# The second layer norm and the tail of the MLP, reworked as a pipeline over the Vector, Scalar and Pool engines and the output stores

A Trainium2 kernel in raw Bass, reviewed for correctness before it was run.

## The reference

~~~python
import jax, jax.numpy as jnp
from jax import lax
import numpy as np
D_MODEL = 1024
BATCH = 1
SEQ = 1024
DEPTH = 1
HEAD_DIM = 64
NSA_HEADS = 8
NSA_KV = 2
SWA_HEADS = 8
SWA_KV = 2
SWA_WINDOW = 128
NSA_CMP_LEN = 32
NSA_CMP_STRIDE = 16
NSA_CMP_HIDDEN = 4 * HEAD_DIM
NSA_SEL_LEN = 64
NSA_TOP_N = 16
NSA_WINDOW = 512
BLOCK_Q = 128
SEL_Q_BLOCK = 64
D_FF = 4 * D_MODEL
LN_EPS = 1e-5
NEG_INF = -1e30
FORCE_SCORE = 1e9
NSA_Q = NSA_HEADS * HEAD_DIM
NSA_KVW = NSA_KV * HEAD_DIM
SWA_Q = SWA_HEADS * HEAD_DIM
SWA_KVW = SWA_KV * HEAD_DIM
IN_SIZES = (NSA_Q, NSA_KVW, NSA_KVW, NSA_KVW, NSA_KVW, NSA_KVW, NSA_KVW, 3 * NSA_HEADS, SWA_Q, SWA_KVW, SWA_KVW, D_MODEL, D_MODEL)
IN_COLS = sum(IN_SIZES)
kernel_name = "nsa_swa_sink_hybrid_deepnorm"
def split_offsets():
    offs, acc = [], 0
    for s in IN_SIZES[:-1]:
        acc += s
        offs.append(acc)
    return offs
def layer_norm(x, g, b):
    xf = x.astype(jnp.float32)
    mu = jnp.mean(xf, -1, keepdims=True)
    var = jnp.mean(jnp.square(xf - mu), -1, keepdims=True)
    y = (xf - mu) * lax.rsqrt(var + LN_EPS)
    return (y * g.astype(jnp.float32) + b.astype(jnp.float32)).astype(x.dtype)
def alibi_slopes(n):
    return jnp.exp2(-8.0 * jnp.arange(1, n + 1, dtype=jnp.float32) / n)
def banded_attention(q, k, v, slopes, window, sinks=None):
    B, S, H, dh = q.shape
    G = k.shape[2]
    R = H // G
    nb = S // BLOCK_Q
    nprev = window // BLOCK_Q
    pad = nprev * BLOCK_Q
    def band(z):
        zp = jnp.pad(z, ((0, 0), (pad, 0), (0, 0), (0, 0))).reshape(B, nb + nprev, BLOCK_Q, G, dh)
        return jnp.concatenate([zp[:, i:i + nb] for i in range(nprev + 1)], axis=2)
    kb, vb = band(k), band(v)
    qb = q.reshape(B, nb, BLOCK_Q, G, R, dh)
    scores = jnp.einsum('bnqgrd,bnkgd->bgrnqk', qb, kb).astype(jnp.float32) * (dh ** -0.5)
    blk = jnp.arange(nb)[:, None] * BLOCK_Q
    t = blk + jnp.arange(BLOCK_Q)[None, :]
    s = blk - pad + jnp.arange((nprev + 1) * BLOCK_Q)[None, :]
    dist = t[:, :, None] - s[:, None, :]
    valid = (dist >= 0) & (dist < window) & (s[:, None, :] >= 0)
    scores = scores - slopes.reshape(G, R, 1, 1, 1) * dist
    scores = jnp.where(valid, scores, NEG_INF)
    if sinks is not None:
        sink = jnp.broadcast_to(sinks.astype(jnp.float32).reshape(1, G, R, 1, 1, 1), scores.shape[:-1] + (1,))
        probs = jax.nn.softmax(jnp.concatenate([scores, sink], -1), -1)[..., :-1]
    else:
        probs = jax.nn.softmax(scores, -1)
    out = jnp.einsum('bgrnqk,bnkgd->bnqgrd', probs.astype(v.dtype), vb)
    return out.reshape(B, S, G, R, dh)
def compress_blocks(blocks, pos, w1, w2):
    h = jax.nn.gelu(jnp.einsum('bclgd,ldf->bcgf', blocks + pos[:, None, :], w1))
    return jnp.einsum('bcgf,fd->bcgd', h, w2)
def selection_overlap(n_c, n_sel):
    ci = jnp.arange(n_c)[:, None] * NSA_CMP_STRIDE
    sj = jnp.arange(n_sel)[None, :] * NSA_SEL_LEN
    ov = jnp.minimum(ci + NSA_CMP_LEN, sj + NSA_SEL_LEN) - jnp.maximum(ci, sj)
    return jnp.clip(ov, 0, None).astype(jnp.float32) / NSA_CMP_LEN
def selected_attention(q, k, v, sel, slopes):
    B, S, G, R, dh = q.shape
    k_top = sel.shape[-1]
    nq = S // SEL_Q_BLOCK
    n_keys = k_top * NSA_SEL_LEN
    k_t = k.transpose(0, 2, 1, 3)
    v_t = v.transpose(0, 2, 1, 3)
    bi = jnp.arange(B)[:, None, None]
    gi = jnp.arange(G)[None, :, None]
    offs = jnp.arange(NSA_SEL_LEN)
    scale = dh ** -0.5
    def one_block(args):
        qb, ib, tb = args
        pos = (ib[..., None] * NSA_SEL_LEN + offs).reshape(B, G, -1)
        kg = k_t[bi, gi, pos].reshape(B, G, SEL_Q_BLOCK, n_keys, dh)
        vg = v_t[bi, gi, pos].reshape(B, G, SEL_Q_BLOCK, n_keys, dh)
        sc = jnp.einsum('bqgrd,bgqnd->bgrqn', qb, kg).astype(jnp.float32) * scale
        dist = tb[:, None] - pos.reshape(B, G, 1, SEL_Q_BLOCK, n_keys)
        sc = sc - slopes.reshape(1, G, R, 1, 1) * dist
        p = jax.nn.softmax(jnp.where(dist >= 0, sc, NEG_INF), -1)
        return jnp.einsum('bgrqn,bgqnd->bqgrd', p.astype(vg.dtype), vg)
    qs = q.reshape(B, nq, SEL_Q_BLOCK, G, R, dh).transpose(1, 0, 2, 3, 4, 5)
    ids = sel.reshape(B, G, nq, SEL_Q_BLOCK, k_top).transpose(2, 0, 1, 3, 4)
    ts = jnp.arange(S).reshape(nq, SEL_Q_BLOCK)
    out = lax.map(one_block, (qs, ids, ts))
    return out.transpose(1, 0, 2, 3, 4, 5).reshape(B, S, G, R, dh)
def nsa_attention(q, kc, vc, ks, vs, kw, vw, gates, slopes, pos_k, w1k, w2k, pos_v, w1v, w2v):
    B, S, G, R, dh = q.shape
    scale = dh ** -0.5
    n_c = (S - NSA_CMP_LEN) // NSA_CMP_STRIDE + 1
    n_sel = S // NSA_SEL_LEN
    k_top = min(NSA_TOP_N, n_sel)
    t = jnp.arange(S)
    idx = jnp.arange(n_c)[:, None] * NSA_CMP_STRIDE + jnp.arange(NSA_CMP_LEN)[None, :]
    k_cmp = compress_blocks(kc[:, idx], pos_k, w1k, w2k)
    v_cmp = compress_blocks(vc[:, idx], pos_v, w1v, w2v)
    sc = jnp.einsum('bsgrd,bcgd->bgrsc', q, k_cmp).astype(jnp.float32) * scale
    blk_end = jnp.arange(n_c) * NSA_CMP_STRIDE + NSA_CMP_LEN - 1
    c_valid = blk_end[None, :] <= t[:, None]
    has_block = (t >= NSA_CMP_LEN - 1).astype(jnp.float32)[:, None]
    p_cmp = jax.nn.softmax(jnp.where(c_valid, sc, NEG_INF), -1) * has_block
    o_cmp = jnp.einsum('bgrsc,bcgd->bsgrd', p_cmp.astype(v_cmp.dtype), v_cmp)
    imp = jnp.einsum('bgrsc,cj->bgsj', p_cmp, selection_overlap(n_c, n_sel))
    j = jnp.arange(n_sel)[None, :]
    cur = (t // NSA_SEL_LEN)[:, None]
    forced = (j == 0) | (j == cur) | (j == cur - 1)
    causal = j * NSA_SEL_LEN <= t[:, None]
    imp = jnp.where(forced, FORCE_SCORE, jnp.where(causal, imp, -FORCE_SCORE))
    _, sel = lax.top_k(imp, k_top)
    o_slc = selected_attention(q, ks, vs, sel, slopes)
    o_win = banded_attention(q.reshape(B, S, G * R, dh), kw, vw, slopes, NSA_WINDOW)
    g = jax.nn.sigmoid(gates.astype(jnp.float32)).astype(q.dtype).reshape(B, S, G, R, 3)
    return g[..., 0:1] * o_cmp + g[..., 1:2] * o_slc + g[..., 2:3] * o_win
def hybrid_mixer(u, w_in, pos_k, w1k, w2k, pos_v, w1v, w2v, sinks, w_branch_a, w_branch_b, w_out):
    B, S, _ = u.shape
    q_a, kc, vc, ks, vs, kw, vw, g_a, q_b, k_b, v_b, gate_a, gate_b = jnp.split(u @ w_in, split_offsets(), axis=-1)
    def heads(z, n):
        return z.reshape(B, S, n, HEAD_DIM)
    slopes = alibi_slopes(SWA_HEADS + NSA_HEADS)
    o_a = nsa_attention(q_a.reshape(B, S, NSA_KV, NSA_HEADS // NSA_KV, HEAD_DIM),
                        heads(kc, NSA_KV), heads(vc, NSA_KV), heads(ks, NSA_KV), heads(vs, NSA_KV),
                        heads(kw, NSA_KV), heads(vw, NSA_KV), g_a, slopes[SWA_HEADS:],
                        pos_k, w1k, w2k, pos_v, w1v, w2v)
    o_b = banded_attention(heads(q_b, SWA_HEADS), heads(k_b, SWA_KV), heads(v_b, SWA_KV),
                           slopes[:SWA_HEADS], SWA_WINDOW, sinks)
    y_a = o_a.reshape(B, S, NSA_Q) @ w_branch_a
    y_b = o_b.reshape(B, S, SWA_Q) @ w_branch_b
    merged = jax.nn.sigmoid(gate_a) * y_a + jax.nn.sigmoid(gate_b) * y_b
    return merged @ w_out
def setup_inputs(seed: int = 0) -> dict:
    key = jax.random.key(seed)
    ks = jax.random.split(key, 18)
    beta = (8.0 * DEPTH) ** -0.25
    def nrm(k, shape, scale):
        return jax.random.normal(k, shape, jnp.float32) * scale
    return {
        "x": nrm(ks[0], (BATCH, SEQ, D_MODEL), 1.0),
        "w_in": nrm(ks[1], (DEPTH, D_MODEL, IN_COLS), D_MODEL ** -0.5),
        "cmp_pos_k": nrm(ks[2], (DEPTH, NSA_CMP_LEN, HEAD_DIM), 0.02),
        "cmp_w1_k": nrm(ks[3], (DEPTH, NSA_CMP_LEN, HEAD_DIM, NSA_CMP_HIDDEN), (NSA_CMP_LEN * HEAD_DIM) ** -0.5),
        "cmp_w2_k": nrm(ks[4], (DEPTH, NSA_CMP_HIDDEN, HEAD_DIM), NSA_CMP_HIDDEN ** -0.5),
        "cmp_pos_v": nrm(ks[5], (DEPTH, NSA_CMP_LEN, HEAD_DIM), 0.02),
        "cmp_w1_v": nrm(ks[6], (DEPTH, NSA_CMP_LEN, HEAD_DIM, NSA_CMP_HIDDEN), (NSA_CMP_LEN * HEAD_DIM) ** -0.5),
        "cmp_w2_v": nrm(ks[7], (DEPTH, NSA_CMP_HIDDEN, HEAD_DIM), NSA_CMP_HIDDEN ** -0.5),
        "sink_logits": nrm(ks[8], (DEPTH, SWA_HEADS), 0.5),
        "w_branch_a": nrm(ks[9], (DEPTH, NSA_Q, D_MODEL), beta * NSA_Q ** -0.5),
        "w_branch_b": nrm(ks[10], (DEPTH, SWA_Q, D_MODEL), beta * SWA_Q ** -0.5),
        "w_out": nrm(ks[11], (DEPTH, D_MODEL, D_MODEL), beta * D_MODEL ** -0.5),
        "ln1_g": 1.0 + nrm(ks[12], (DEPTH, D_MODEL), 0.02),
        "ln1_b": nrm(ks[13], (DEPTH, D_MODEL), 0.02),
        "w_up": nrm(ks[14], (DEPTH, D_MODEL, D_FF), D_MODEL ** -0.5),
        "w_down": nrm(ks[15], (DEPTH, D_FF, D_MODEL), beta * D_FF ** -0.5),
        "ln2_g": 1.0 + nrm(ks[16], (DEPTH, D_MODEL), 0.02),
        "ln2_b": nrm(ks[17], (DEPTH, D_MODEL), 0.02),
    }
def reference(x, w_in, cmp_pos_k, cmp_w1_k, cmp_w2_k, cmp_pos_v, cmp_w1_v, cmp_w2_v, sink_logits,
              w_branch_a, w_branch_b, w_out, ln1_g, ln1_b, w_up, w_down, ln2_g, ln2_b):
    alpha = (2.0 * DEPTH) ** 0.25
    h = x
    for l in range(DEPTH):
        mix = hybrid_mixer(h, w_in[l], cmp_pos_k[l], cmp_w1_k[l], cmp_w2_k[l], cmp_pos_v[l], cmp_w1_v[l],
                           cmp_w2_v[l], sink_logits[l], w_branch_a[l], w_branch_b[l], w_out[l])
        h = layer_norm(alpha * h + mix, ln1_g[l], ln1_b[l])
        ff = jnp.square(jax.nn.relu(h @ w_up[l])) @ w_down[l]
        h = layer_norm(alpha * h + ff, ln2_g[l], ln2_b[l])
    return h
_drawn_inputs = setup_inputs
def setup_inputs(seed=0):
    import zlib
    import numpy as np
    out = dict(_drawn_inputs(seed))
    spreads = {}
    factors = {'cmp_pos_k': 8.0,
     'cmp_w1_k': 8.0,
     'cmp_w2_k': 7.933,
     'cmp_pos_v': 8.0,
     'cmp_w1_v': 3.642,
     'sink_logits': 8.0,
     'ln1_g': 2.774,
     'ln2_g': 8.172,
     'ln2_b': 8.219,
     'ln1_b': 6.667}
    for name, (base, spread) in spreads.items():
        noise = np.random.default_rng([zlib.crc32(name.encode()), seed]).standard_normal(out[name].shape)
        drawn = base * np.exp(spread * noise) if base else spread * noise
        out[name] = __import__('jax').numpy.asarray(drawn.astype(out[name].dtype))
    for name, factor in factors.items():
        out[name] = (out[name] * factor).astype(out[name].dtype)
    return out
~~~

## The kernel before

This version passed the check below.

Parts that the change does not touch are left out, as marked.

~~~python
from contextlib import ExitStack
import numpy as np
import concourse.bass as bass
from concourse import mybir
F32 = mybir.dt.float32
F32R = mybir.dt.float32r
ALU = mybir.AluOpType
ACT = mybir.ActivationFunctionType
P = 128
SEQ = 1024
D_MODEL = 1024
HEAD_DIM = 64
HEADS = 8
KV = 2
R = HEADS // KV
CMP_LEN = 32
CMP_STRIDE = 16
CMP_HIDDEN = 4 * HEAD_DIM
SWA_WINDOW = 128
NSA_WINDOW = 512
D_FF = 4 * D_MODEL
LN_EPS = 1e-5
MASKED = 2.0 ** 100
ALPHA = 2.0 ** 0.25
QB = SEQ // P
KT = D_MODEL // P
HALF = 512
CB = 64
CT = CMP_LEN * HEAD_DIM // P
BRANCHES = 3
CHUNK = 2
CHUNKS = D_FF // (CHUNK * P)
KVW = KV * HEAD_DIM
COL_QA = 0
COL_KC = HEADS * HEAD_DIM
COL_VC = COL_KC + KVW
COL_KS = COL_VC + KVW
COL_VS = COL_KS + KVW
COL_KW = COL_VS + KVW
COL_VW = COL_KW + KVW
COL_GA = COL_VW + KVW
COL_QB = COL_GA + BRANCHES * HEADS
COL_KB = COL_QB + HEADS * HEAD_DIM
COL_VB = COL_KB + KVW
COL_GATE_A = COL_VB + KVW
COL_GATE_B = COL_GATE_A + D_MODEL
SLOPES = [2.0 ** (-8.0 * (i + 1) / (2 * HEADS)) for i in range(2 * HEADS)]
PT_RING = 4
HANDOVER = 0.15
GELU_IN = (2.0 / np.pi) ** 0.5
def at_least(engine, sem, count):
    if not (isinstance(count, int) and count <= 0):
        engine.wait_ge(sem, count)
def attention_units():
    units, step, part, seg, block = [], 0, 0, 0, 0
# ... lines 56 to 91 left out
def attention_orders(units, q_free, score_free, block_free):
# ... lines 93 to 111 left out
    def needs(kind, u, i, n):
        return {"stage_high": {"scores": q_free[min(n, len(q_free) - 1)]}, "stage_low": {"stage_high": n + 1},
# ... lines 114 to 117 left out
                "sums": {"exp": n + 1}, "scale": {"sums": n + 1},
                "turn": {"scale": u["part0"] + len(u["parts"]), "low": n - 2}, "high": {"turn": n + 1, "weigh": n + 1 - PT_RING},
                "low": {"high": n + 1}, "weigh": {"low": n + 1, "out": u["step"]},
                "out_low": {"weigh": u["block0"] + len(u["blocks"]), "out": n}, "out": {"out_low": n + 1}}[kind]
    free = dict.fromkeys(engines, 0.0)
    orders = {engine: [] for engine in engines}
    while any(len(ends[kind]) < len(work[kind]) for kind in work):
        ready = []
        for engine, kinds in engines.items():
            for rank, kind in enumerate(kinds):
# ... lines 128 to 130 left out
                need = needs(kind, *work[kind][n], n)
                if all(len(ends[k]) >= count for k, count in need.items()):
                    start = max([free[engine]] + [ends[k][count - 1] + HANDOVER for k, count in need.items() if count > 0])
                    ready.append((start, rank, engine, kind, n))
        start, _, engine, kind, n = min(ready)
# ... lines 136 to 140 left out
def layer(nc, x, w_in, pos_k, w1_k, w2_k, pos_v, w1_v, w2_v, sinks, w_branch_a, w_branch_b, w_out,
# ... lines 142 to 147 left out
    def sem(name):
        return ctx.enter_context(nc.semaphore(name))
    ident = sb("ident", 0, [P, P])
    sink_row = sb("sink_row", 0.5625, [P, HEADS])
    sink_neg = sb("sink_neg", 0.59375, [P, HEADS])
    eps = sb("eps", 0.625, [P, 1])
    bn = sb("bn", 0.75, [P, 2, 2, 6])
    mv = sb("mv", 0.875, [P, 2, 2])
# ... lines 156 to 161 left out
    merged = sb("merged", 2, [P, KT, SEQ])
    uh = [sb(f"uh{i}", 2 + 16 * i, [P, CHUNK, SEQ], F32R) for i in range(2)]
    ul = [sb(f"ul{i}", 10 + 16 * i, [P, CHUNK, SEQ], F32R) for i in range(2)]
    w_raw = [sb(f"w_raw{i}", 34 + 4 * i, [P, KT, P]) for i in range(2)]
    w_hi = [sb(f"w_hi{i}", 42 + 4 * i, [P, KT, P], F32R) for i in range(2)]
# ... lines 167 to 203 left out
    sg_b = sb("sg_b", 190, [P, SEQ])
    acc = sb("acc", 122, [P, QB, D_MODEL])
    mst_hi = [sb(f"mst_hi{i}", 154 + 4 * i, [P, KT, P], F32R) for i in range(2)]
    mst_lo = [sb(f"mst_lo{i}", 162 + 4 * i, [P, KT, P], F32R) for i in range(2)]
    relu = [sb(f"relu{i}", 154 + 4 * i, [P, SEQ]) for i in range(2)]
    usq = [sb(f"usq{i}", 162 + 4 * i, [P, SEQ]) for i in range(2)]
    row_raw = [sb(f"row_raw{i}", 170 + 4 * i, [P, D_MODEL]) for i in range(2)]
    ln_g = sb("ln_g", 178, [P, D_MODEL])
    ln_b = sb("ln_b", 182, [P, D_MODEL])
    wd_hi = [sb(f"wd_hi{i}", 186 + 4 * i, [P, D_MODEL], F32R) for i in range(2)]
    x_raw = [sb(f"x_raw{i}", 194 + 4 * i, [P, D_MODEL]) for i in range(2)]
    g_in = sb("g_in", 194, [P, 2 * 2 * P])
    g_t = sb("g_t", 196, [P, 2 * 2 * P])
    g_u = sb("g_u", 198, [P, 2 * 2 * P])
    g_out = sb("g_out", 200, [P, 2, 2, KV, CB])
    vT = sb("vT", 194, [P, SEQ])
    gaT = sb("gaT", 198, [P, SEQ])
    wb_raw = sb("wb_raw", 194, [P, KT, P])
    wb_hi = sb("wb_hi", 198, [P, KT, P], F32R)
    wd_lo = [sb(f"wd_lo{i}", 194 + 4 * i, [P, D_MODEL], F32R) for i in range(2)]
    k_hi["cmp"] = sb("k_hi_cmp", 202, [P, KV, CB], F32R)
    k_lo["cmp"] = sb("k_lo_cmp", 202.5, [P, KV, CB], F32R)
    v_hl["cmp"] = sb("v_hl_cmp", 203, [P, 1, KV, 2 * HEAD_DIM], F32R)
    gate = sb("gate", 204, [P, QB, BRANCHES * HEADS])
    wb_lo = sb("wb_lo", 202, [P, KT, P], F32R)
    ps = ctx.enter_context(nc.psum_tensor("ps", [P, 8, HALF], F32))
    def wide(bank):
        return ps[:, bank:bank + 2, :].rearrange("p a b -> p (a b)")
    def score_row(part):
        b = score_bank[part]
        return ps[:, b:min(b + 2, SCORE_BANKS), :].rearrange("p a b -> p (a b)")
    def tiles(bank):
        return ps[:, bank:bank + 2, :].rearrange("p a (b c) -> p (a b) c", c=P)
    TURN, OUT_BANK = (4, 5, 6), 7
    HIDDEN_BANK, SMALL_BANK = 6, 7
    Y_A, Y_B = 4, 6
    const_ready = sem("const_ready")
    masks_ready = sem("masks_ready")
    pool_step = sem("pool_step")
    small_in = sem("small_in")
    sinks_in = sem("sinks_in")
    cmp_w_in = sem("cmp_w_in")
    x_in = [sem(f"x_in{i}") for i in range(2)]
    x_turned = [sem(f"x_turned{i}") for i in range(2)]
    xh_ready = [sem(f"xh_ready{i}") for i in range(2)]
    xl_ready = [sem(f"xl_ready{i}") for i in range(2)]
    w_loaded = [sem(f"w_loaded{i}") for i in range(2)]
# ... lines 251 to 297 left out
    merged_ready = sem("merged_ready")
    wo_loaded = [sem(f"wo_loaded{i}") for i in range(KT)]
    wo_hi_ready = sem("wo_hi_ready")
    wo_lo_ready = sem("wo_lo_ready")
    row_loaded = [sem(f"row_loaded{i}") for i in range(2)]
    row_hi_ready = [sem(f"row_hi_ready{i}") for i in range(2)]
    row_lo_ready = [sem(f"row_lo_ready{i}") for i in range(2)]
    mst_head_hi = sem("mst_head_hi")
    mst_head_lo = sem("mst_head_lo")
    mst_hi_ready = [sem(f"mst_hi_ready{i}") for i in range(2)]
    mst_lo_ready = [sem(f"mst_lo_ready{i}") for i in range(2)]
    mix_done = [sem(f"mix_done{i}") for i in range(2)]
    xres_in = [sem(f"xres_in{i}") for i in range(2)]
    z_ready = [sem(f"z_ready{i}") for i in range(2)]
    ln_step = sem("ln_step")
    var_ready = sem("var_ready")
    std_ready = sem("std_ready")
    normed = sem("normed")
    ln_scaled = sem("ln_scaled")
    ln_done = sem("ln_done")
    ln_in = sem("ln_in")
    h_turned = sem("h_turned")
    hh_ready = sem("hh_ready")
    hl_ready = sem("hl_ready")
    residual_ready = sem("residual_ready")
    relu_ready = [sem(f"relu_ready{i}") for i in range(2)]
    usq_ready = [sem(f"usq_ready{i}") for i in range(2)]
    uh_ready = [sem(f"uh_ready{i}") for i in range(2)]
    ul_ready = [sem(f"ul_ready{i}") for i in range(2)]
    down_done = sem("down_done")
    down_added = sem("down_added")
    stored = sem("stored")
    units, STEPS, SEGS, BLOCKS = attention_units()
    last_unit_of = {}
    for u in units:
        u["buffer"] = {"swa": f"swa{u['step'] % 2}", "slc": "slc", "wc": "wc"}[u["kind"]]
        shares = {"slc": ("slc",), "wc": ("wc", "swa0", "swa1")}.get(u["kind"], (u["buffer"],))
        before = [last_unit_of[b] for b in shares if b in last_unit_of]
        u["buffer_free"] = max((b["block0"] + len(b["blocks"]) for b in before), default=0)
        last_unit_of[u["buffer"]] = u
    parts_of = [sum(len(u["parts"]) for u in units if u["step"] <= step) for step in range(STEPS)]
    q_free = [0, 0] + parts_of[:STEPS - 2]
    SCORE_BANKS = 4
    score_bank, scores_free, holds, at_bank = [], [], [(0, 0)] * SCORE_BANKS, 0
    for u in units:
        for p in u["parts"]:
            banks = -(-max(s["score0"] + s["keys"] for s in p) // HALF)
            at_bank += at_bank % banks
            score_bank.append(at_bank % SCORE_BANKS)
# ... lines 347 to 349 left out
    orders = attention_orders(units, q_free, [parts for parts, _ in scores_free],
                              [u["buffer_free"] for u in units])
    def probs(u):
        return {"swa": p_swa[u["step"] % 2], "slc": p_slc, "wc": p_wc}[u["kind"]]
    def slope(u, s):
        return float(SLOPES[(0 if u["kind"] == "swa" else HEADS) + R * u["g"] + s["r"]])
    def query_scale(u, r):
        return float(np.float32(-HEAD_DIM ** -0.5 / slope(u, {"r": r})))
    def table(u, s):
        if s["what"] == "cmp":
            return t_cmp[:, u["qb"], :]
        t = {"slc": t_slc, "win": t_win, "swa": t_swa}[s["what"]]
        return t[:, s["table0"]:s["table0"] + s["keys"]]
    def heads_out(u):
        return qb_ if u["kind"] == "swa" else qa
    N_BEFORE_MERGE = 17
    W_COLS = {0: COL_KC, 1: COL_VC, 10: COL_KS, 11: COL_VS, 12: COL_KW, 13: COL_VW, 14: COL_KB, 15: COL_VB,
              16: COL_GA}
    GATE_USE = (9, 8)
    UP_USE = (GATE_USE[0] + KT, GATE_USE[1] + KT)
    WO_SLOTS = len(wo_raw)
    def columns(w, col):
        return w[0, :, bass.ds(col, P)].rearrange("(k p) c -> p k c", p=P)
    block = ctx.enter_context(nc.Block())
    @block.sync
    def _(sp):
        def load_x(n, slot, tile, loaded, used):
            at_least(sp, used[slot], n)
            sp.dma_start(x_raw[slot][:, :], x[0, bass.ds(tile * P, P), :]).then_inc(loaded[slot], 16)
        def load_w(slot, n, src):
            at_least(sp, w_lo_ready[slot], n)
            sp.dma_start(w_raw[slot][:, :, :], src).then_inc(w_loaded[slot], 16)
        def load_row(slot, n, src):
            at_least(sp, row_lo_ready[slot], n)
            sp.dma_start(row_raw[slot][:, :], src).then_inc(row_loaded[slot], 16)
        load_x(0, 0, 0, x_in, x_turned)
        load_x(0, 1, 1, x_in, x_turned)
        sp.dma_start(pos_nat[0:CT, :], pos_k[0].rearrange("(t l) d -> t (l d)", l=2)).then_inc(small_in, 16)
        sp.dma_start(pos_nat[CT:2 * CT, :], pos_v[0].rearrange("(t l) d -> t (l d)", l=2)).then_inc(small_in, 16)
        load_w(0, 0, columns(w_in, W_COLS[0]))
        load_w(1, 0, columns(w_in, W_COLS[1]))
        with sp.Fori(1, QB // 2) as i:
            for slot in range(2):
# ... lines 393 to 413 left out
        def load_branches(j):
            for half, w in enumerate((w_branch_a, w_branch_b)):
                sp.dma_start(wb_raw[:, 4 * half:4 * half + 4, :], columns(w, j * P)).then_inc(wb_loaded, 16)
        sp.wait_ge(x_turned[0], 2 * uses)
        sp.wait_ge(x_turned[1], 2 * uses)
# ... lines 419 to 438 left out
        load_w(1, UP_USE[1], columns(w_up, P))
        sp.dma_start(ln_g[:, :], ln1_g[0].partition_broadcast(P)).then_inc(ln_in, 16)
        sp.dma_start(ln_b[:, :], ln1_b[0].partition_broadcast(P)).then_inc(ln_in, 16)
        with sp.Fori(1, QB // 2) as i:
            for slot in range(2):
                load_x(i, slot, i * 2 + slot, xres_in, z_ready)
        for slot in range(CHUNK):
            load_row(slot, 0, w_down[0, slot * P:(slot + 1) * P, :])
        for slot in range(CHUNK):
            load_w(slot, UP_USE[slot] + 1, columns(w_up, (CHUNK + slot) * P))
        sp.wait_ge(ln_done, QB)
        sp.dma_start(ln_g[:, :], ln2_g[0].partition_broadcast(P)).then_inc(ln_in, 16)
        sp.dma_start(ln_b[:, :], ln2_b[0].partition_broadcast(P)).then_inc(ln_in, 16)
        with sp.Fori(0, CHUNKS - 2) as c:
            for slot in range(CHUNK):
                load_w(slot, c + (UP_USE[slot] + 2), columns(w_up, (c * CHUNK + (2 * CHUNK + slot)) * P))
            for slot in range(CHUNK):
                load_row(slot, c + 1, w_down[0, bass.ds((c * CHUNK + (CHUNK + slot)) * P, P), :])
        for slot in range(CHUNK):
            load_row(slot, CHUNKS - 1, w_down[0, ((CHUNKS - 1) * CHUNK + slot) * P:((CHUNKS - 1) * CHUNK + slot + 1) * P, :])
        for t in range(QB):
            sp.wait_ge(ln_done, QB + t + 1)
            sp.dma_start(out[0, t * P:(t + 1) * P, :], acc[:, t, :]).then_inc(stored, 16)
        sp.wait_ge(stored, 16 * QB)
    @block.gpsimd
    def _(pool):
        pool.memset(ident[:, :], 0.0).then_inc(pool_step, 1)
        pool.wait_ge(pool_step, 1)
        pool.affine_select(out=ident[:, :], in_=ident[:, :], pattern=[[-1, P]], compare_op=ALU.not_equal,
                           fill=1.0, base=0, channel_multiplier=1).then_inc(const_ready, 1)
        pool.memset(eps[:, :], LN_EPS).then_inc(const_ready, 1)
        pool.memset(seen[:, :], 1.0).then_inc(pool_step, 1)
        for kind in range(2):
            pool.memset(cx[kind][:, :, :, CB - 1:CB], 0.0).then_inc(pool_step, 1)
        pool.wait_ge(pool_step, 2)
        pool.affine_select(out=seen[:, :], in_=seen[:, :], pattern=[[0, 1]], compare_op=ALU.is_ge,
                           fill=0.0, base=-(CMP_LEN - 1), channel_multiplier=1).then_inc(const_ready, 1)
        pool.wait_ge(pos_ready, 1)
        pool.wait_ge(kc_ready, 3)
        pool.wait_ge(product_taken[0], 1)
        pool.wait_ge(vc_ready, 3)
        pool.wait_ge(product_taken[1], 1)
        for kind in range(2):
            for g in range(KV):
                seq = kcs[2 * kind + g][:, :].rearrange("p (c t two) -> p two t c", t=CT // 2, two=2)
                for late in range(2):
                    rows = slice(late * CT // 2, (late + 1) * CT // 2)
                    pos = posT[:, kind * CT + late * CT // 2:kind * CT + (late + 1) * CT // 2]
                    pool.tensor_tensor(cx[kind][:, rows, g, 0:CB - 1], seq[:, 0, :, late:late + CB - 1],
                                       pos.unsqueeze(2).to_broadcast([P, CT // 2, CB - 1]),
                                       ALU.add).then_inc(cx_ready, 1)
        pool.wait_ge(product_done[0], GATE_USE[0])
        pool.iota(t_swa[:, :], [[-1, 2 * P]], base=P, channel_multiplier=1,
# ... lines 492 to 508 left out
        def place_sinks(u):
            at_least(pool, probs_turned, u["buffer_free"])
            keys = u["parts"][0][0]["keys"]
            pool.tensor_copy(probs(u)[:, :, keys], sink_neg[:, R * u["g"]:R * (u["g"] + 1)]).then_inc(sinks_placed, 1)
        def scale_probs(u, part):
            pool.wait_ge(scale_ready, u["part0"] + part + 1)
            for s in u["parts"][part]:
                row = probs(u)[:, s["r"], s["at"]:s["at"] + s["keys"]]
                gate_col = BRANCHES * (R * u["g"] + s["r"]) + {"cmp": 0, "slc": 1, "win": 2, "swa": 0}[s["what"]]
                pool.tensor_scalar(row, row, row_s[:, u["number"] % 2, s["column"]:s["column"] + 1],
                                   1.0 if u["kind"] == "swa" else gate[:, u["qb"], gate_col:gate_col + 1],
                                   ALU.mult, ALU.mult).then_inc(probs_ready, 1)
        pool.wait_ge(consts_done, 2)
        for what, u, i in orders["pool"]:
            if what == "sinks":
                place_sinks(u)
            else:
                scale_probs(u, i)
        for j in range(KT - 1):
            pool.wait_ge(gated, j * 2 + 2)
            pool.tensor_tensor(merged[:, j, :], sg_a[:, :], sg_b[:, :], ALU.add).then_inc(merged_ready, 1)
        def norm_affine(t, count, done):
            pool.wait_ge(normed, count + 1)
            pool.tensor_tensor(acc[:, t, :], acc[:, t, :], ln_g[:, :], ALU.mult).then_inc(ln_scaled, 1)
            pool.wait_ge(ln_scaled, count + 1)
            pool.tensor_tensor(acc[:, t, :], acc[:, t, :], ln_b[:, :], ALU.add).then_inc(ln_done, 1)
        pool.wait_ge(ln_in, 32)
        for t in range(QB):
            norm_affine(t, t, ln_done)
        for t in range(QB):
            pool.wait_ge(h_turned, t + 1)
            pool.tensor_scalar(acc[:, t, :], acc[:, t, :], ALPHA, 1.0, ALU.mult, ALU.mult).then_inc(residual_ready, 1)
        with pool.Fori(0, CHUNKS) as c:
            for slot in range(CHUNK):
                pool.wait_ge(relu_ready[slot], c + 1)
                pool.wait_ge(ul_ready[slot], c + 1)
                pool.tensor_tensor(usq[slot][:, :], relu[slot][:, :], relu[slot][:, :],
                                   ALU.mult).then_inc(usq_ready[slot], 1)
        pool.wait_ge(ln_in, 64)
        for t in range(QB):
            norm_affine(t, t + QB, ln_done)
    @block.scalar
    def _(act):
        def split_x(n, slot, tile):
            act.wait_ge(x_turned[slot], n + 1)
            act.activation(xh[:, :, bass.ds(tile * P, P)], tiles(4 + 2 * slot), ACT.Copy).then_inc(xh_ready[slot], 1)
        def split_w(slot, n):
            act.wait_ge(w_loaded[slot], (n + 1) * 16)
            at_least(act, product_done[slot], n)
            act.activation(w_hi[slot][:, :, :], w_raw[slot][:, :, :], ACT.Copy).then_inc(w_hi_ready[slot], 1)
        split_x(0, 0, 0)
        split_x(0, 1, 1)
        with act.Fori(1, QB // 2) as i:
            for slot in range(2):
                split_x(i, slot, i * 2 + slot)
        split_w(0, 0)
        split_w(1, 0)
        split_w(0, 1)
        act.wait_ge(product_done[0], 1)
        for g in range(KV):
            rows = slice(g * HEAD_DIM, (g + 1) * HEAD_DIM)
            act.activation(kcs[g][0:HEAD_DIM, :], wide(0)[rows, :], ACT.Copy).then_inc(kc_ready, 1)
# ... lines 571 to 579 left out
        act.wait_ge(gelu_step, 3)
        act.activation(g_u[:, :], g_t[:, :], ACT.Tanh, scale=float(GELU_IN)).then_inc(tanh_done, 1)
        def keys_high(what, slot, n):
            act.wait_ge(product_done[slot], n + 1)
# ... lines 584 to 620 left out
        def stage_queries(u):
            step = u["step"]
            at_least(act, scores_done, q_free[step])
            for r in range(R):
                rows = slice((r % 2) * HEAD_DIM, (r % 2 + 1) * HEAD_DIM)
                act.activation(q_st[step % 2][rows, r, :],
                               heads_out(u)[rows, 2 * u["g"] + r // 2, u["qb"] * P:(u["qb"] + 1) * P],
                               ACT.Copy, scale=query_scale(u, r)).then_inc(q_hi_ready, 1)
        def exps(u, part):
            p = probs(u)
            for s in u["parts"][part]:
# ... lines 632 to 636 left out
                row = p[:, s["r"], s["at"]:s["at"] + s["keys"] + (u["kind"] == "swa")]
                act.activation(row, row, ACT.Exp, scale=-1.0, bias=m_neg[:, n, c:c + 1],
                               accum_out=row_l[:, n, c:c + 1]).then_inc(exp_done, 1)
        def turned_high(u, i):
# ... lines 641 to 684 left out
        with act.Fori(1, KT - 1) as j:
            merge(j, True)
        merge(KT - 1, False)
        def stage_merged(slot, n, tile):
            at_least(act, mix_done[slot], n)
            act.activation(mst_hi[slot][:, :, :], merged[:, :, bass.ds(tile * P, P)],
                           ACT.Copy).then_inc(mst_hi_ready[slot], 1)
        def deviation(slot, count):
            act.wait_ge(var_ready, count + 1)
            act.activation(rstd[:, slot, 0:1], mv[:, slot, 1:2], ACT.Sqrt, bias=eps[:, :]).then_inc(std_ready, 1)
        for k in range(KT):
            act.wait_ge(wo_loaded[k], 16)
# ... lines 697 to 707 left out
        with act.Fori(0, QB // 2 - 1) as i:
            for slot in range(2):
                deviation(slot, i * 2 + slot)
                stage_merged(slot, i + 1, (i + 1) * 2 + slot)
        for slot in range(2):
            deviation(slot, QB - 2 + slot)
        split_w(1, UP_USE[1])
        act.wait_ge(mix_done[1], QB // 2)
# ... lines 716 to 726 left out
        def down_weights(c):
            for slot in range(CHUNK):
                act.wait_ge(row_loaded[slot], (c + 1) * 16)
                at_least(act, down_done, c * 16)
                act.activation(wd_hi[slot][:, :], row_raw[slot][:, :], ACT.Copy).then_inc(row_hi_ready[slot], 1)
        def mlp_step(c, parity, ups, splits):
            down_weights(c)
            if ups:
                for slot in range(CHUNK):
                    if splits:
                        split_w(slot, c + (UP_USE[slot] + 2))
                    relu_out(slot, c + 1)
                for slot in range(CHUNK):
                    hidden_high(slot, c + 1, 1 - parity)
        for slot in range(CHUNK):
            split_w(slot, UP_USE[slot] + 1)
            relu_out(slot, 0)
        for slot in range(CHUNK):
            hidden_high(slot, 0, 0)
        mlp_step(0, 0, True, True)
        mlp_step(1, 1, True, True)
        with act.Fori(1, CHUNKS // 2 - 1) as i:
            mlp_step(i * 2, 0, True, True)
            mlp_step(i * 2 + 1, 1, True, True)
        mlp_step(CHUNKS - 2, 0, True, False)
        mlp_step(CHUNKS - 1, 1, False, False)
        for t in range(QB):
            deviation(t % 2, QB + t)
    @block.vector
    def _(dve):
        def split_x(n, slot, tile):
            dve.wait_ge(xh_ready[slot], n + 1)
            cols = bass.ds(tile * P, P)
            dve.tensor_tensor(xl[:, :, cols], tiles(4 + 2 * slot), xh[:, :, cols],
                              ALU.subtract).then_inc(xl_ready[slot], 1)
        def split_w(slot, n):
            dve.wait_ge(w_hi_ready[slot], n + 1)
            dve.tensor_tensor(w_lo[slot][:, :, :], w_raw[slot][:, :, :], w_hi[slot][:, :, :],
                              ALU.subtract).then_inc(w_lo_ready[slot], 1)
        dve.wait_ge(pos_turned, 1)
        dve.tensor_copy(posT[:, :], ps[:, SMALL_BANK, 0:2 * CT]).then_inc(pos_ready, 1)
        split_x(0, 0, 0)
        split_x(0, 1, 1)
        with dve.Fori(1, QB // 2) as i:
            for slot in range(2):
                split_x(i, slot, i * 2 + slot)
        split_w(0, 0)
        split_w(1, 0)
        split_w(0, 1)
# ... lines 776 to 786 left out
        dve.wait_ge(hidden_copied, 1)
        dve.tensor_tensor(g_t[:, :], g_in[:, :], g_in[:, :], ALU.mult).then_inc(gelu_step, 1)
        dve.wait_ge(gelu_step, 1)
        dve.tensor_scalar(g_t[:, :], g_t[:, :], 0.044715, 1.0, ALU.mult, ALU.add).then_inc(gelu_step, 1)
        dve.wait_ge(gelu_step, 2)
        dve.tensor_tensor(g_t[:, :], g_t[:, :], g_in[:, :], ALU.mult).then_inc(gelu_step, 1)
        dve.wait_ge(tanh_done, 1)
        dve.tensor_scalar(g_u[:, :], g_u[:, :], 1.0, 0.5, ALU.add, ALU.mult).then_inc(gelu_step, 1)
        dve.wait_ge(gelu_step, 4)
        dve.tensor_tensor(g_out[:, :, :, :, :].rearrange("p a b g c -> p (a b g c)"), g_u[:, :], g_in[:, :],
                          ALU.mult).then_inc(gelu_ready, 1)
        def keys_low(what, slot, number):
            dve.wait_ge(kv_hi_ready, 4 * number + 4)
# ... lines 800 to 829 left out
        dve.wait_ge(sinks_in, 16)
        dve.tensor_scalar(sink_neg[:, :], sink_row[:, :], -1.0, None, ALU.mult).then_inc(consts_done, 1)
        dve.wait_ge(gate_ready, 1)
        cmp_gates = gate[:, 0, :].rearrange("p (h b) -> p h b", b=BRANCHES)[:, :, 0]
        dve.tensor_scalar(cmp_gates, cmp_gates, seen[:, :], None, ALU.mult).then_inc(consts_done, 1)
        dve.wait_ge(consts_done, 2)
        def stage_queries(u):
            step = u["step"]
            for r in range(R):
# ... lines 839 to 841 left out
                dve.scalar_tensor_tensor(
                    out=q_st[step % 2][other, r, :],
                    in0=heads_out(u)[rows, 2 * u["g"] + r // 2, u["qb"] * P:(u["qb"] + 1) * P],
                    scalar=query_scale(u, r), in1=q_st[step % 2][rows, r, :],
                    op0=ALU.mult, op1=ALU.subtract).then_inc(q_lo_ready, 1)
        def maxima(u, part):
            p = probs(u)
# ... lines 849 to 851 left out
            for s in u["parts"][part]:
                c, h = s["column"], R * u["g"] + s["r"]
                start = sink_neg[:, h:h + 1] if u["kind"] == "swa" else 3e38
                dve.tensor_tensor_reduce(out=p[:, s["r"], s["at"]:s["at"] + s["keys"]],
                                         in0=row[:, s["score0"]:s["score0"] + s["keys"]],
                                         in1=table(u, s), scale=slope(u, s), scalar=start, op0=ALU.add, op1=ALU.min,
                                         accum_out=m_neg[:, u["number"] % 2, c:c + 1]).then_inc(row_max, 1)
        def one_over_sums(u, part):
            n, segs = u["number"] % 2, u["parts"][part]
            dve.wait_ge(exp_done, segs[-1]["number"] + 1)
            cols = slice(segs[0]["column"], segs[-1]["column"] + 1)
            dve.reciprocal(row_s[:, n, cols], row_l[:, n, cols]).then_inc(scale_ready, 1)
        def turned_low(u, i):
            t = u["block0"] + i
# ... lines 866 to 869 left out
        def outputs(u):
# ... lines 871 to 873 left out
            for odd in range(2):
                dve.tensor_tensor(heads_out(u)[odd * HEAD_DIM:(odd + 1) * HEAD_DIM, 2 * u["g"]:2 * u["g"] + 2,
                                               u["qb"] * P:(u["qb"] + 1) * P],
                                  both[:, odd], low[:, odd], ALU.add).then_inc(o_ready, 1)
        dve.wait_ge(masks_ready, 10)
        for what, u, i in orders["dve"]:
# ... lines 880 to 898 left out
        def merge(j, more):
# ... lines 900 to 909 left out
            for slot, sg, bank in ((0, sg_a, Y_A), (1, sg_b, Y_B)):
                dve.wait_ge(sg_ready[slot], j + 1)
                dve.wait_ge(y_done[slot], j + 1)
                dve.tensor_tensor(sg[:, :], sg[:, :], wide(bank), ALU.mult).then_inc(gated, 1)
        with dve.Fori(0, KT - 1) as j:
            merge(j, True)
        merge(KT - 1, False)
        def split_row(slot, n, lo, hi):
            dve.wait_ge(row_hi_ready[slot], n + 1)
            dve.tensor_tensor(lo, row_raw[slot][:, :], hi, ALU.subtract).then_inc(row_lo_ready[slot], 1)
# ... lines 920 to 923 left out
        STEPS_OF_NORM = 3
        def norm(t, slot, count):
            for half in range(2):
                dve.bn_stats(bn[:, slot, half, :], acc[:, t, half * HALF:(half + 1) * HALF]).then_inc(ln_step, 1)
            dve.wait_ge(ln_step, count * STEPS_OF_NORM + 2)
            dve.bn_aggr(mv[:, slot, :], bn[:, slot, :, :].rearrange("p a b -> p (a b)")).then_inc(var_ready, 1)
            dve.wait_ge(std_ready, count + 1)
            dve.reciprocal(rstd[:, slot, 1:2], rstd[:, slot, 0:1]).then_inc(ln_step, 1)
            dve.wait_ge(ln_step, count * STEPS_OF_NORM + 3)
            dve.tensor_scalar(acc[:, t, :], acc[:, t, :], mv[:, slot, 0:1], rstd[:, slot, 1:2],
                              ALU.subtract, ALU.mult).then_inc(normed, 1)
        def add_residual(slot, n, t):
            dve.wait_ge(xres_in[slot], (n + 1) * 16)
            dve.wait_ge(mix_done[slot], n + 1)
            dve.scalar_tensor_tensor(out=acc[:, t, :], in0=x_raw[slot][:, :], scalar=ALPHA, in1=wide(2 * slot),
                                     op0=ALU.mult, op1=ALU.add).then_inc(z_ready[slot], 1)
            dve.wait_ge(z_ready[slot], n + 1)
        for slot in range(2):
# ... lines 942 to 944 left out
            if slot == 0:
                dve.wait_ge(gated, 2 * KT)
                dve.tensor_tensor(merged[:, KT - 1, :], sg_a[:, :], sg_b[:, :], ALU.add).then_inc(merged_ready, 1)
        for slot in range(2):
            dve.wait_ge(mst_hi_ready[slot], 1)
# ... lines 950 to 952 left out
        for i in range(QB // 2 - 1):
            for slot in range(2):
                add_residual(slot, i, i * 2 + slot)
                norm(i * 2 + slot, slot, i * 2 + slot)
                stage_merged(slot, i + 1, (i + 1) * 2 + slot)
        for slot in range(2):
            add_residual(slot, QB // 2 - 1, QB - 2 + slot)
            norm(QB - 2 + slot, slot, QB - 2 + slot)
        split_w(1, UP_USE[1])
        for t in range(QB):
# ... lines 963 to 965 left out
        def hidden_low(slot, c, parity):
            dve.wait_ge(uh_ready[slot], c + 1)
            dve.tensor_tensor(ul[parity][:, slot, :], usq[slot][:, :], uh[parity][:, slot, :],
                              ALU.subtract).then_inc(ul_ready[slot], 1)
        def add_down(c, q):
            dve.wait_ge(down_done, c * 16 + (q + 1))
            cols = acc[:, q // 2, (q % 2) * HALF:(q % 2 + 1) * HALF]
            dve.tensor_tensor(cols, cols, ps[:, 4 + q % 4, :], ALU.add).then_inc(down_added, 1)
        def mlp_step(c, parity, ups, splits):
            for slot in range(CHUNK):
                split_row(slot, c, wd_lo[slot][:, :], wd_hi[slot][:, :])
            if splits:
                for slot in range(CHUNK):
                    split_w(slot, c + (UP_USE[slot] + 2))
            if ups:
                hidden_low(0, c + 1, 1 - parity)
            for q in range(16):
                if ups and q == 3:
                    hidden_low(1, c + 1, 1 - parity)
                add_down(c, q)
        for slot in range(CHUNK):
            dve.sem_inc(ul_ready[slot], 1)
        for slot in range(CHUNK):
            split_w(slot, UP_USE[slot] + 1)
        for slot in range(CHUNK):
            hidden_low(slot, 0, 0)
        dve.wait_ge(residual_ready, QB)
        with dve.Fori(0, CHUNKS // 2 - 1) as i:
            mlp_step(i * 2, 0, True, True)
            mlp_step(i * 2 + 1, 1, True, True)
        mlp_step(CHUNKS - 2, 0, True, False)
        mlp_step(CHUNKS - 1, 1, False, False)
        for t in range(QB):
            dve.wait_ge(down_added, 16 * (CHUNKS - 1) + 2 * t + 2)
            norm(t, t % 2, QB + t)
    @block.tensor
    def _(pe):
        def turn_x(n, slot):
            pe.wait_ge(x_in[slot], (n + 1) * 16)
            at_least(pe, xl_ready[slot], n)
            for k in range(KT):
                last = pe.transpose(tiles(4 + 2 * slot)[:, k, :], x_raw[slot][:, k * P:(k + 1) * P], ident[:, :])
            last.then_inc(x_turned[slot], 1)
        def product(slot, n, hi, lo, taken):
            pe.wait_ge(w_lo_ready[slot], n + 1)
            at_least(pe, product_taken[slot], taken)
            for k in range(KT):
                for p, (w, a) in enumerate(((w_hi, hi), (w_hi, lo), (w_lo, hi))):
                    for half in range(2):
                        last = pe.matmul(ps[:, 2 * slot + half, :], w[slot][:, k, :],
                                         a[:, k, half * HALF:(half + 1) * HALF],
                                         start=(k == 0 and p == 0), stop=(k == KT - 1 and p == 2))
            last.then_inc(product_done[slot], 1)
        pe.wait_ge(const_ready, 1)
        pe.wait_ge(small_in, 32)
        pe.transpose(ps[:, SMALL_BANK, 0:2 * CT], pos_nat[:, :], ident[0:2 * CT, 0:2 * CT]).then_inc(pos_turned, 1)
# ... lines 1022 to 1070 left out
        turn_values(gaT, 3, 0, 8)
        def in_banks(start, count):
            edges = [start] + [e for e in (HALF, 2 * HALF) if start < e < start + count] + [start + count]
            return [(a - start, b - a) for a, b in zip(edges, edges[1:])]
        def scores(u, part):
# ... lines 1076 to 1151 left out
        with pe.Fori(1, KT) as j:
            merge(j)
        def mix(n, slot, head_first=False):
            if head_first:
                pe.wait_ge(mst_head_lo, slot + 1)
# ... lines 1157 to 1176 left out
        for t in range(QB):
            pe.wait_ge(ln_done, t + 1)
            at_least(pe, hl_ready, t - 1)
            for k in range(KT):
# ... lines 1181 to 1186 left out
        def down(c, parity):
# ... lines 1188 to 1190 left out
            for q in range(16):
                if q >= 4:
                    pe.wait_ge(down_added, c * 16 + (q - 3))
                else:
                    at_least(pe, down_added, c * 16 + (q - 3) if not isinstance(c, int) or c else 0)
# ... lines 1196 to 1219 left out
_INS = ["x", "w_in", "cmp_pos_k", "cmp_w1_k", "cmp_w2_k", "cmp_pos_v", "cmp_w1_v", "cmp_w2_v", "sink_logits",
        "w_branch_a", "w_branch_b", "w_out", "ln1_g", "ln1_b", "w_up", "w_down", "ln2_g", "ln2_b"]
def kernel(**inputs):
# ... lines 1223 to 1226 left out
    args = [nc.dram_tensor(name, a.shape, mybir.dt.from_np(a.dtype), kind="ExternalInput").ap()
            for name, a in arrays.items()]
    args.append(nc.dram_tensor("out_h", (1, SEQ, D_MODEL), F32, kind="ExternalOutput").ap())
# ... lines 1230 to 1232 left out
~~~

## The change

The second layer norm used to start after the last down-projection chunk had been added to every row tile, and it ran mostly as one serial chain. The change folds it into the last chunk. As soon as both halves of a row tile are added, the Vector engine takes its statistics, the Scalar engine normalises it with a per-row scale and shift, the Vector engine applies the gain and the Pool engine adds the bias. The last two tiles get their bias from the Vector engine, so that the slower Pool engine does not lengthen the tail, and each tile is stored once it is finished. Per-tile statistics buffers and a new set of semaphores remove the sharing between tiles.

~~~diff
--- before.py
+++ after.py
@@ -225,8 +225,11 @@
     k_lo["cmp"] = sb("k_lo_cmp", 202.5, [P, KV, CB], F32R)
     v_hl["cmp"] = sb("v_hl_cmp", 203, [P, 1, KV, 2 * HEAD_DIM], F32R)
     gate = sb("gate", 204, [P, QB, BRANCHES * HEADS])
     wb_lo = sb("wb_lo", 202, [P, KT, P], F32R)
+    bn2 = sb("bn2", 202, [P, QB, 2, 6])
+    mv2 = sb("mv2", 202.5, [P, QB, 2])
+    rstd2 = sb("rstd2", 202.625, [P, QB, 3])
     ps = ctx.enter_context(nc.psum_tensor("ps", [P, 8, HALF], F32))
     def wide(bank):
         return ps[:, bank:bank + 2, :].rearrange("p a b -> p (a b)")
     def score_row(part):
@@ -315,8 +318,16 @@
     normed = sem("normed")
     ln_scaled = sem("ln_scaled")
     ln_done = sem("ln_done")
     ln_in = sem("ln_in")
+    stats_ready = sem("stats_ready")
+    var2_ready = sem("var2_ready")
+    std2_ready = sem("std2_ready")
+    rstd2_step = sem("rstd2_step")
+    shift_ready = sem("shift_ready")
+    normed2 = sem("normed2")
+    scaled2 = sem("scaled2")
+    out_ready = sem("out_ready")
     h_turned = sem("h_turned")
     hh_ready = sem("hh_ready")
     hl_ready = sem("hl_ready")
     residual_ready = sem("residual_ready")
@@ -367,8 +378,9 @@
               16: COL_GA}
     GATE_USE = (9, 8)
     UP_USE = (GATE_USE[0] + KT, GATE_USE[1] + KT)
     WO_SLOTS = len(wo_raw)
+    SHIFTED_BY_POOL = QB - 2
     def columns(w, col):
         return w[0, :, bass.ds(col, P)].rearrange("(k p) c -> p k c", p=P)
     block = ctx.enter_context(nc.Block())
     @block.sync
@@ -456,9 +468,9 @@
                 load_row(slot, c + 1, w_down[0, bass.ds((c * CHUNK + (CHUNK + slot)) * P, P), :])
         for slot in range(CHUNK):
             load_row(slot, CHUNKS - 1, w_down[0, ((CHUNKS - 1) * CHUNK + slot) * P:((CHUNKS - 1) * CHUNK + slot + 1) * P, :])
         for t in range(QB):
-            sp.wait_ge(ln_done, QB + t + 1)
+            sp.wait_ge(out_ready, t + 1)
             sp.dma_start(out[0, t * P:(t + 1) * P, :], acc[:, t, :]).then_inc(stored, 16)
         sp.wait_ge(stored, 16 * QB)
     @block.gpsimd
     def _(pool):
@@ -526,16 +538,16 @@
                 scale_probs(u, i)
         for j in range(KT - 1):
             pool.wait_ge(gated, j * 2 + 2)
             pool.tensor_tensor(merged[:, j, :], sg_a[:, :], sg_b[:, :], ALU.add).then_inc(merged_ready, 1)
-        def norm_affine(t, count, done):
-            pool.wait_ge(normed, count + 1)
+        def norm_affine(t):
+            pool.wait_ge(normed, t + 1)
             pool.tensor_tensor(acc[:, t, :], acc[:, t, :], ln_g[:, :], ALU.mult).then_inc(ln_scaled, 1)
-            pool.wait_ge(ln_scaled, count + 1)
+            pool.wait_ge(ln_scaled, t + 1)
             pool.tensor_tensor(acc[:, t, :], acc[:, t, :], ln_b[:, :], ALU.add).then_inc(ln_done, 1)
         pool.wait_ge(ln_in, 32)
         for t in range(QB):
-            norm_affine(t, t, ln_done)
+            norm_affine(t)
         for t in range(QB):
             pool.wait_ge(h_turned, t + 1)
             pool.tensor_scalar(acc[:, t, :], acc[:, t, :], ALPHA, 1.0, ALU.mult, ALU.mult).then_inc(residual_ready, 1)
         with pool.Fori(0, CHUNKS) as c:
@@ -543,11 +555,11 @@
                 pool.wait_ge(relu_ready[slot], c + 1)
                 pool.wait_ge(ul_ready[slot], c + 1)
                 pool.tensor_tensor(usq[slot][:, :], relu[slot][:, :], relu[slot][:, :],
                                    ALU.mult).then_inc(usq_ready[slot], 1)
-        pool.wait_ge(ln_in, 64)
-        for t in range(QB):
-            norm_affine(t, t + QB, ln_done)
+        for t in range(SHIFTED_BY_POOL):
+            pool.wait_ge(scaled2, t + 1)
+            pool.tensor_tensor(acc[:, t, :], acc[:, t, :], ln_b[:, :], ALU.add).then_inc(out_ready, 1)
     @block.scalar
     def _(act):
         def split_x(n, slot, tile):
             act.wait_ge(x_turned[slot], n + 1)
@@ -749,10 +761,18 @@
             mlp_step(i * 2, 0, True, True)
             mlp_step(i * 2 + 1, 1, True, True)
         mlp_step(CHUNKS - 2, 0, True, False)
         mlp_step(CHUNKS - 1, 1, False, False)
+        def deviation2(t):
+            act.wait_ge(var2_ready, t + 1)
+            act.activation(rstd2[:, t, 0:1], mv2[:, t, 1:2], ACT.Sqrt, bias=eps[:, :]).then_inc(std2_ready, 1)
+        deviation2(0)
         for t in range(QB):
-            deviation(t % 2, QB + t)
+            act.wait_ge(shift_ready, t + 1)
+            act.activation(acc[:, t, :], acc[:, t, :], ACT.Identity, scale=rstd2[:, t, 1:2],
+                           bias=rstd2[:, t, 2:3]).then_inc(normed2, 1)
+            if t + 1 < QB:
+                deviation2(t + 1)
     @block.vector
     def _(dve):
         def split_x(n, slot, tile):
             dve.wait_ge(xh_ready[slot], n + 1)
@@ -993,12 +1013,44 @@
         with dve.Fori(0, CHUNKS // 2 - 1) as i:
             mlp_step(i * 2, 0, True, True)
             mlp_step(i * 2 + 1, 1, True, True)
         mlp_step(CHUNKS - 2, 0, True, False)
-        mlp_step(CHUNKS - 1, 1, False, False)
+        for slot in range(CHUNK):
+            split_row(slot, CHUNKS - 1, wd_lo[slot][:, :], wd_hi[slot][:, :])
+        def statistics(t):
+            dve.wait_ge(down_added, 16 * (CHUNKS - 1) + 2 * t + 2)
+            for half in range(2):
+                dve.bn_stats(bn2[:, t, half, :], acc[:, t, half * HALF:(half + 1) * HALF]).then_inc(stats_ready, 1)
+        def mean_and_variance(t):
+            dve.wait_ge(stats_ready, 2 * t + 2)
+            dve.bn_aggr(mv2[:, t, :], bn2[:, t, :, :].rearrange("p a b -> p (a b)")).then_inc(var2_ready, 1)
+        def scale_and_shift(t):
+            dve.wait_ge(std2_ready, t + 1)
+            dve.reciprocal(rstd2[:, t, 1:2], rstd2[:, t, 0:1]).then_inc(rstd2_step, 1)
+            dve.wait_ge(rstd2_step, t + 1)
+            dve.tensor_scalar(rstd2[:, t, 2:3], mv2[:, t, 0:1], rstd2[:, t, 1:2], -1.0,
+                              ALU.mult, ALU.mult).then_inc(shift_ready, 1)
+        def scale_rows(t):
+            dve.wait_ge(normed2, t + 1)
+            dve.tensor_tensor(acc[:, t, :], acc[:, t, :], ln_g[:, :], ALU.mult).then_inc(scaled2, 1)
+        def shift_rows(t):
+            dve.wait_ge(scaled2, t + 1)
+            dve.tensor_tensor(acc[:, t, :], acc[:, t, :], ln_b[:, :], ALU.add).then_inc(out_ready, 1)
+        dve.wait_ge(ln_in, 64)
         for t in range(QB):
-            dve.wait_ge(down_added, 16 * (CHUNKS - 1) + 2 * t + 2)
-            norm(t, t % 2, QB + t)
+            add_down(CHUNKS - 1, 2 * t)
+            add_down(CHUNKS - 1, 2 * t + 1)
+            if t >= 1:
+                scale_and_shift(t - 1)
+            statistics(t)
+            if t >= 2:
+                scale_rows(t - 2)
+            mean_and_variance(t)
+        scale_and_shift(QB - 1)
+        scale_rows(QB - 2)
+        shift_rows(QB - 2)
+        scale_rows(QB - 1)
+        shift_rows(QB - 1)
     @block.tensor
     def _(pe):
         def turn_x(n, slot):
             pe.wait_ge(x_in[slot], (n + 1) * 16)
~~~

## The check

The check is the build for the chip, then a run in the instruction-level simulator with its race detector on. The run must end, and the outputs must be finite and agree with the reference within bounds. The ways it can end:

A. it passes
B. a data race: two accesses to the same memory (SBUF, PSUM or DRAM) that nothing orders, a PSUM bank conflict among them
C. a semaphore race: a wait that different increments can meet, or an increment or clear that is not ordered with a wait and can change what the wait sees
D. deadlock or hang: instructions wait on each other for ever, whether the build finds the cycle, the simulator stops, or the run times out
E. NaN or inf turns up in an output or on the way
F. wrong values: finite, but they differ from the reference by more than the check allows
G. a read of memory that was never written or still holds another tile's data, or an access out of bounds
H. the build refuses the kernel: no space, an operand or instruction that the hardware rules do not allow, or a check of the builder such as low-precision accumulation
I. the chip stops the program with an error

## The review, before the run

**Counts and deadlock.** The Vector tail replaces `mlp_step(CHUNKS - 1, 1, False, False)` with the same two `split_row` calls and the same sixteen `add_down` calls in the same order. PE's bank reuse, `pe.wait_ge(down_added, c * 16 + (q - 3))`, is still served.

Trip t=1 waits `std2_ready` 1, which needs only `var2_ready` 1 from trip 0. Trip t=2 waits `normed2` 1, which needs `shift_ready` 1 from trip 1. On the Scalar engine, `deviation2(t + 1)` needs `var2_ready` t+2, which the Vector engine posts in trip t+1 without waiting for anything later.

At the end, `scale_and_shift(7)` needs `std2_ready` 8, which follows `normed2` 7 and `var2_ready` 8, both already reachable. `scaled2` reaches 7 and 8 just before the two `shift_rows` calls. There is no cycle.

**Leftover counters.** `ln_done`, `normed`, `ln_scaled`, `ln_step`, `var_ready` and `std_ready` now stop after the first norm, and no remaining visible wait asks for more. `sp.wait_ge(ln_done, QB)` before the second gain and bias load is still met.

**Buffers.**
- `bn2` takes 384 bytes at 202 KiB, `mv2` 64 bytes at 202.5 and `rstd2` 96 bytes at 202.625, so they are disjoint.
- They lie over `k_hi_cmp`, `k_lo_cmp` and `wb_lo`, whose last readers precede the mix. `wd_lo` ends at 202 and `gate` starts at 204.
- Every cell of the three that is read was written earlier in the same tile's chain.

**`acc` inside the chain.** `bn_stats` waits for `down_added`. The Scalar rewrite follows `stats_ready`, `var2_ready`, `std2_ready` and `shift_ready`. The gain waits for `normed2`, and the bias waits for `scaled2`. Pool dropped its own `ln_in` wait, but `scaled2` comes after `dve.wait_ge(ln_in, 64)`, so `ln_b` is covered transitively.

**Numerics and operands.** `mean * rstd * -1` used as the bias of `ACT.Identity` with scale `rstd` is the same normalisation. The Trainium skill ("ScalarE: Activation LUTs") allows both as `[128,1]` operands. Shapes match the earlier `bn_stats` and `bn_aggr` use.

**The doubtful place: `out_ready`.** It has two producers. Pool posts six increments for tiles 0 to 5 with `ALU.add).then_inc(out_ready, 1)` under `pool.wait_ge(scaled2, t + 1)`. The Vector engine posts two for tiles 6 and 7 from `shift_rows`. SP reads it as a prefix count: `sp.wait_ge(out_ready, t + 1)`, then stores tile t.

That is sound only if Pool's sixth increment always precedes the Vector engine's first. `shift_rows(QB - 2)` waits for `scaled2` 7, an increment of its own engine. `scale_rows(6)` waits for `normed2` 7, from the Scalar engine, which waits on nothing from Pool. No semaphore goes from Pool back to the Vector or Scalar engine in this tail.

The value 6 can therefore be five Pool increments plus the Vector engine's tile 6. SP would then store tile 5 while Pool is still adding its bias. The value 7 can likewise be five plus two. Only the wait for 8, the full total, is unambiguous.

Timing may hide this. After `scale_rows(5)`, the Vector engine has the last aggregate, a Scalar round trip and two full-row operations of about 1.2 µs each, roughly 3 µs. Pool's add of 1024 floats is about 2.2 µs, since the Trainium skill ("GPSIMD Engine Reference") gives it about half the Vector rate. The simulated outputs are probably right, but margin is not order, and a detector of ambiguous waits should object.

By contrast, `merged_ready` also has Pool and Vector increments, but its handover runs through the `mst_head_*` stages, part of which is not shown. The new semaphore has no such link.

`out_ready` deserves the least trust. The fault could be reported as a memory race on `acc[:, 5, :]`, but the semaphore itself is the more direct report.

A 0.15, B 0.12, C 0.64, D 0.02, E 0.01, F 0.02, G 0.01, H 0.02, I 0.01

Forecast: C

## The result

The version failed with a semaphore race.

~~~text
SemaphoreRace: DVE (I-5408) increments semaphore 212:out_ready from 6 to 7 and is not ordered after SP (I-453)'s wait for it >= 1, which can be met by Pool (I-1078) (incremented it to 1) and also by this update: on hardware the wait may pass after either.
~~~

## The repair

A later version passed the same check. Against the failing version:

~~~diff
--- before.py
+++ after.py
@@ -321,18 +321,19 @@
     ln_in = sem("ln_in")
     stats_ready = sem("stats_ready")
     var2_ready = sem("var2_ready")
     std2_ready = sem("std2_ready")
     rstd2_step = sem("rstd2_step")
     shift_ready = sem("shift_ready")
     normed2 = sem("normed2")
     scaled2 = sem("scaled2")
     out_ready = sem("out_ready")
+    late_out_ready = sem("late_out_ready")
     h_turned = sem("h_turned")
     hh_ready = sem("hh_ready")
     hl_ready = sem("hl_ready")
     residual_ready = sem("residual_ready")
     relu_ready = [sem(f"relu_ready{i}") for i in range(2)]
     usq_ready = [sem(f"usq_ready{i}") for i in range(2)]
     uh_ready = [sem(f"uh_ready{i}") for i in range(2)]
     ul_ready = [sem(f"ul_ready{i}") for i in range(2)]
     down_done = sem("down_done")
@@ -463,19 +464,22 @@
         sp.dma_start(ln_b[:, :], ln2_b[0].partition_broadcast(P)).then_inc(ln_in, 16)
         with sp.Fori(0, CHUNKS - 2) as c:
             for slot in range(CHUNK):
                 load_w(slot, c + (UP_USE[slot] + 2), columns(w_up, (c * CHUNK + (2 * CHUNK + slot)) * P))
             for slot in range(CHUNK):
                 load_row(slot, c + 1, w_down[0, bass.ds((c * CHUNK + (CHUNK + slot)) * P, P), :])
         for slot in range(CHUNK):
             load_row(slot, CHUNKS - 1, w_down[0, ((CHUNKS - 1) * CHUNK + slot) * P:((CHUNKS - 1) * CHUNK + slot + 1) * P, :])
         for t in range(QB):
-            sp.wait_ge(out_ready, t + 1)
+            if t < SHIFTED_BY_POOL:
+                sp.wait_ge(out_ready, t + 1)
+            else:
+                sp.wait_ge(late_out_ready, t - SHIFTED_BY_POOL + 1)
             sp.dma_start(out[0, t * P:(t + 1) * P, :], acc[:, t, :]).then_inc(stored, 16)
         sp.wait_ge(stored, 16 * QB)
     @block.gpsimd
     def _(pool):
         pool.memset(ident[:, :], 0.0).then_inc(pool_step, 1)
         pool.wait_ge(pool_step, 1)
         pool.affine_select(out=ident[:, :], in_=ident[:, :], pattern=[[-1, P]], compare_op=ALU.not_equal,
                            fill=1.0, base=0, channel_multiplier=1).then_inc(const_ready, 1)
         pool.memset(eps[:, :], LN_EPS).then_inc(const_ready, 1)
@@ -1028,19 +1032,19 @@
             dve.reciprocal(rstd2[:, t, 1:2], rstd2[:, t, 0:1]).then_inc(rstd2_step, 1)
             dve.wait_ge(rstd2_step, t + 1)
             dve.tensor_scalar(rstd2[:, t, 2:3], mv2[:, t, 0:1], rstd2[:, t, 1:2], -1.0,
                               ALU.mult, ALU.mult).then_inc(shift_ready, 1)
         def scale_rows(t):
             dve.wait_ge(normed2, t + 1)
             dve.tensor_tensor(acc[:, t, :], acc[:, t, :], ln_g[:, :], ALU.mult).then_inc(scaled2, 1)
         def shift_rows(t):
             dve.wait_ge(scaled2, t + 1)
-            dve.tensor_tensor(acc[:, t, :], acc[:, t, :], ln_b[:, :], ALU.add).then_inc(out_ready, 1)
+            dve.tensor_tensor(acc[:, t, :], acc[:, t, :], ln_b[:, :], ALU.add).then_inc(late_out_ready, 1)
         dve.wait_ge(ln_in, 64)
         for t in range(QB):
             add_down(CHUNKS - 1, 2 * t)
             add_down(CHUNKS - 1, 2 * t + 1)
             if t >= 1:
                 scale_and_shift(t - 1)
             statistics(t)
             if t >= 2:
                 scale_rows(t - 2)
~~~

## Which parts matter

Each of these was run through the same check:

- only the part of the repair at lines 330 to 330 (from `h_turned = sem("h_turned")`) of the failing version: failed with a semaphore race, as before
- the repair without its part at lines 472 to 472 (from `sp.wait_ge(out_ready, t + 1)`) of the failing version: deadlocked ("DeadlockException: Deadlock detected! / simulate(): machine quiescent with 5 timeline(s) still parked — deadlock: /   core 0 I-10843: parked on SemWait { wait: SyncWait { sync_type: semaphore, id: 97, ant_name: Some("barrier_Pool_Activation_PE_DVE_SP_release"), wait_mode: sem_ge_imm, wait_value: Some(1), wait_reg: None }, receive_overhead_ns: 4 }")
- the repair without its part at lines 1037 to 1037 (from `dve.tensor_tensor(acc[:, t, :], acc[:, t, :], ln_b[:, :], ALU.add).the`) of the failing version: failed with a semaphore race, as before

## Why

The fault is one counter with two producers whose increments nothing orders against each other. Pool posts six increments, for tiles 0 to 5, with `ALU.add).then_inc(out_ready, 1)` under `pool.wait_ge(scaled2, t + 1)`. The Vector engine posts two more on the same semaphore from `shift_rows(QB - 2)` and `shift_rows(QB - 1)`. SP reads the total as a prefix: `sp.wait_ge(out_ready, t + 1)`, then it stores tile t.

The prefix reading needs the increments to arrive in tile order, and no line makes them do so. Pool waits for the Vector engine through `scaled2`. In this tail the Vector engine waits on `row_hi_ready`, `ln_in`, `down_done`, `down_added`, `stats_ready`, `std2_ready`, `rstd2_step`, `normed2` and `scaled2`, and Pool posts none of them there. The Scalar engine waits on `var2_ready` and `shift_ready`, which the Vector engine posts. SP's waits release nothing either, since its stores post only `stored`, which only SP is shown waiting on.

So the Vector engine may finish tiles 6 and 7 before Pool has added the bias to any tile. The count 1 may then mean tile 6, and the count 2 tiles 6 and 7, while SP takes them for tiles 0 and 1. More generally, the value t + 1 for t from 0 to 5 can be t Pool increments plus one from the Vector engine, or, from the value 2 up, t - 1 plus two.

The message fits this. In the simulated run Pool's six came first, so the Vector update took the counter "from 6 to 7". The detector still found that update not ordered after "SP (I-453)'s wait for it >= 1", which Pool's first increment met in the run and which the Vector update could also have met. The order seen in the run was timing only.

The repair gives the Vector engine its own counter. `shift_rows` now posts `late_out_ready`, and SP waits on `out_ready` for tiles 0 to 5 and on `late_out_ready`, counts 1 and 2, for tiles 6 and 7. Each counter then has one producer, whose increments follow its program order, which is tile order. This is a cure: each wait now names the engine that finished the tile.

The runs of parts show that the Vector line and the SP lines are both needed:

- The part with no more than the declaration failed with the same race, since nothing uses the new name.
- Without the Vector line, both engines still increment `out_ready`, and the race was reported again. SP would also wait for a `late_out_ready` that nobody posts, but that run printed no hang.
- Without the SP lines, the simulation deadlocked. In code order, SP reaches trip t=6 of its store loop and waits for `out_ready` >= 7. Pool's loop over `SHIFTED_BY_POOL` = 6 has ended after six increments, and the Vector engine's two go to the other semaphore. No instruction is left to raise the count. The printed entry shows one instruction parked at a barrier release; it does not name SP's wait.

The rest of the change, including the statistics buffers, the Scalar normalisation and the order of the Vector tail, stayed as it was in the version that passed. The evidence does not show how far Pool would have to lag for wrong rows to appear. A single repair that kept one counter, by making the Vector engine wait for Pool's sixth increment, is not run.

## On a chip

It could do harm: if Pool lagged behind the Vector engine's last tiles, SP could store a row tile before its `ln_b` was added or while it was being added, and `out` could be wrong with no error. This rests on the code and on the tool's "on hardware the wait may pass after either"; the Trainium skill ("DMA: Bandwidth & Descriptors") reports the like case of two DMAs sharing a semaphore, where one filled the count for the other and stale data was read. No run on a chip is shown, and in the simulated run Pool's six increments came first.

## The review in hindsight

The review named the cause and chose the right letter. The deciding step was to list both producers of `out_ready` and then look for a return edge: "No semaphore goes from Pool back to the Vector or Scalar engine in this tail." It also kept timing apart from order, with "margin is not order", which is why the likely correct output did not sway the forecast.

Two details of a correct account can be sharpened. The review worked out the closest case, five Pool increments plus tile 6 at the value 6, and covered the lower counts with "Only the wait for 8, the full total, is unambiguous." With no order at all, the Vector update can stand in at any count from 1, and the wait the tool named was the one for >= 1.

It also set the value 7 beside the value 6 with "The value 7 can likewise be five plus two." That is true, and the wait has mixed sources, but Pool posts only six, so a count of 7 always includes the Vector engine's tile 6, and the store of tile 6 is safe there. The data at risk are tiles 0 to 5.

## What to carry to other kernels

When work that one engine did is split between two, look at every semaphore that both now post as a running count. A wait for n, short of the full total, read as "the first n are done" holds only if the increments must come in that order, for instance by one compute engine's program order or by a wait, direct or through other engines, of one producer on the other. Otherwise give each producer its own semaphore and change the posting line and the waiting line together: here one without the other gave the race again or a deadlock. A run in which the increments happened to come in the right order does not show that they must.
